# A change to a kernel

A Trainium2 kernel in raw Bass. Each change is traced through the code before it is run; then its result is given, and at the end why.

## The inputs

From the reference program:

~~~python
D_MODEL = 1024
BATCH = 1
SEQ = 1024
DEPTH = 1
DEC_BATCH = 8
DEC_SEQ = 1
PAST_LEN = 1024
PAGE_SIZE = 128
DIL_GROUPS = ((128, 1), (512, 4), (2048, 16))
N_GROUPS = len(DIL_GROUPS)
HEADS_PER_GROUP = 4
ATT_HEADS = N_GROUPS * HEADS_PER_GROUP
ATT_HEAD_DIM = 64
ATT_WIDTH = ATT_HEADS * ATT_HEAD_DIM
ATT_OUT_WIDTH = HEADS_PER_GROUP * ATT_HEAD_DIM
ALIBI_EXP = 8.0
DN_HEADS = 4
DN_HEAD_DIM = 128
DN_WIDTH = DN_HEADS * DN_HEAD_DIM
DN_CONV = 4
DN_CHUNK = 64
DT_MIN = 1e-3
DT_MAX = 1e-1
D_FF = 2816
FFN_CONV = 3
DEEPNORM_ALPHA = (2 * DEPTH) ** 0.25
DEEPNORM_BETA = (8 * DEPTH) ** -0.25
LN_EPS = 1e-5
RMS_EPS = 1e-6
OFF_DN_QKV = 3 * ATT_WIDTH
OFF_DN_Z = OFF_DN_QKV + 3 * DN_WIDTH
OFF_DN_BETA = OFF_DN_Z + DN_WIDTH
OFF_DN_A = OFF_DN_BETA + DN_HEADS
OFF_GATE = OFF_DN_A + DN_HEADS
IN_WIDTH = OFF_GATE + 2 * D_MODEL
kernel_name = 'hybrid_dilated_attn_gated_deltanet_convffn_deepnorm_step'
~~~

The reference program's inputs, by name, type and shape:

~~~text
x_prompt: float32 [1, 1024, 1024]
x_sample: float32 [8, 1, 1024]
cache_kv_w128: float32 [1, 8, 128, 2, 4, 64]
cache_kv_w512: float32 [1, 8, 512, 2, 4, 64]
cache_kv_w2048: float32 [1, 8, 1024, 2, 4, 64]
state_dn_conv: float32 [1, 8, 3, 1536]
state_dn_S: float32 [1, 8, 4, 128, 128]
state_ffn_conv: float32 [1, 8, 2, 2816]
w_in: float32 [1, 1024, 6408]
w_dn_conv: float32 [1, 4, 1536]
dn_a_log: float32 [1, 4]
dn_dt_bias: float32 [1, 4]
dn_onorm_w: float32 [1, 128]
w_att_out: float32 [1, 256, 1024]
w_dn_out: float32 [1, 512, 1024]
w_o: float32 [1, 1024, 1024]
ln1_g: float32 [1, 1024]
ln1_b: float32 [1, 1024]
w_up: float32 [1, 1024, 5632]
w_ffn_conv: float32 [1, 3, 2816]
b_ffn_conv: float32 [1, 2816]
w_down: float32 [1, 2816, 1024]
ln2_g: float32 [1, 1024]
ln2_b: float32 [1, 1024]
~~~

## The kernel

This version passes the check below. Parts that the changes do not touch are left out, as marked.

~~~python
import numpy as np
import concourse.bass as bass
from concourse import mybir
from contextlib import ExitStack
F32 = mybir.dt.float32
F32R = mybir.dt.float32r
ALU = mybir.AluOpType
ACT = mybir.ActivationFunctionType
AX = mybir.AxisListType
P = 128
D_MODEL, SEQ, SAMPLES = 1024, 1024, 8
D_FF = 2816
# ... lines 13 to 15 left out
DN_H, DN_D = 4, 128
# ... lines 17 to 35 left out
TILES = SEQ // P
PAST = (128, 512, 1024)
SKEYS = (8, 8, 4)
SK = sum(SKEYS)
# ... lines 40 to 59 left out
HB = P // 2
QB = HB // 2
D_TRI, D_NEG, D_ONE, D_LEV, D_IDQ, D_END = np.cumsum([0, P, P, P, 5 * QB, QB]).tolist()
def third(j):
    return slice(j * TW, (j + 1) * TW)
def build(nc, I, O):
    ctx = ExitStack()
    with ctx:
        def sem(name):
            return ctx.enter_context(nc.semaphore(name))
        def held(stack, name, shape, dt=F32):
            return stack.enter_context(nc.sbuf_tensor(name, shape, dt))
        att_scr = nc.dram_tensor("att_scr", [GROUPS, SEQ, HPG * 66], F32).ap()
        dn_scr = nc.dram_tensor("dn_scr", [16, P, TOK], F32).ap()
        g_scr = nc.dram_tensor("g_scr", [TILES, DN_H * P], F32).ap()
# ... lines 75 to 82 left out
        ident = cst[:, C_ID:C_ID + P]
# ... lines 84 to 110 left out
        with middle:
            oh = held(middle, "oh", [P, 6, TOK], F32R)
            ol = held(middle, "ol", [P, 6, TOK], F32R)
            keys = qkv[:, 0:SK // 4, 0:SEQ].rearrange("p t (j e) -> p t j e", e=256)
            vals = qkv[:, 6:6 + SK // 4, 0:SEQ].rearrange("p t (j e) -> p t j e", e=256)
# ... lines 116 to 120 left out
            with ExitStack() as zone:
# ... lines 122 to 124 left out
                ssc = held(zone, "ssc", [P, SK, 4])
                sbias = held(zone, "sbias", [P, SK, 4])
# ... lines 127 to 143 left out
            with part:
# ... lines 145 to 150 left out
                Xw, Loff, Yw = (held(part, n, [P, 4, HB]) for n in ("Xw", "Loff", "Yw"))
                LTq, XTq, Lo32, X, Y = (held(part, n, [P, 4, QB]) for n in ("LTq", "XTq", "Lo32", "X", "Y"))
                Lb = [held(part, f"Lb{n}", [P, 4, QB]) for n in range(2)]
                gT = held(part, "gT", [DN_H * TILES, P])
                qkt = held(part, "qkt", [P, 8, P])
                four = lambda ap: ap.rearrange("p (h k) -> p h k", h=4)
                XTf = four(XT[:])
# ... lines 158 to 186 left out
        B56 = ctx.enter_context(nc.psum_tensor("B56", [P, 2, 512], F32))
# ... lines 188 to 225 left out
        half_set = sem("half_set")
        values_in = sem("values_in")
        ss_ready, rs_ready = sem("ss_ready"), sem("rs_ready")
        cf_pe, cf_dve, cf_act = sem("cf_pe"), sem("cf_dve"), sem("cf_act")
        g_turned, g_stored, g_in = sem("g_turned"), sem("g_stored"), sem("g_in")
        decay_sum, decay_exp, decay_weighted = sem("decay_sum"), sem("decay_exp"), sem("decay_weighted")
        front_done = sem("front_done")
        squared, k_summed, k_rooted = sem("squared"), sem("k_summed"), sem("k_rooted")
        kd_ready, vp_ready, at_ready = sem("kd_ready"), sem("vp_ready"), sem("at_ready")
# ... lines 235 to 242 stand in the diff
        o_squared, o_summed, o_rooted, on_ready, on_done, of_ready, of_high, of_low = (
            sem("o_squared"), sem("o_summed"), sem("o_rooted"), sem("on_ready"), sem("on_done"), sem("of_ready"),
            sem("of_high"), sem("of_low"))
        ae_ready, ae_exp, ao_ready, ao_done, ao_high, ao_low = (
            sem("ae_ready"), sem("ae_exp"), sem("ao_ready"), sem("ao_done"), sem("ao_high"), sem("ao_low"))
# ... lines 248 to 254 stand in the diff
                for half in (0, 1):
                    yield i * 2 + (first + half), half, i
        def peeled(first, count):
            for n in range(first, first + count):
                yield n, n % 2, None
        def after(eng, s, n):
            if not (isinstance(n, int) and n <= 0):
                eng.wait_ge(s, n)
        def bulk(eng):
# ... lines 264 to 309 left out
        QUARTER = [slice(n * QB, (n + 1) * QB) for n in range(4)]
        def quarter_blocks(which=range(4)):
            for h in range(DN_H):
                for n in which:
                    yield h, n, QUARTER[n], slice(h * QB, (h + 1) * QB)
        QUARTERS = 18
        LEVELS = 6
        class Beside:
            def __init__(self, u, par, units, quarter, start_unit):
                self.u, self.par, self.units, self.quarter, self.start_unit, self.c = (
                    u, par, units, quarter, start_unit, 0)
            def run(self, n):
                end = min(self.c + n, QUARTERS * self.units)
                for c in range(self.c, end):
                    x, q = c // QUARTERS, c % QUARTERS
                    if q == 0:
                        self.start_unit(self.u + x, (self.par + x) % 2)
                    self.quarter(self.u + x, (self.par + x) % 2, q // 6, q % 6)
                self.c = end
            def rest(self):
                self.run(QUARTERS * self.units)
        def tiles():
            u = U_GATE + EARLY
# ... lines 333 to 339 stand in the diff
                    yield f, j, 2 * f + j
            for f in range(KT):
                yield f, 2, 2 * KT + f
        MIX_SLICE = 3 * U_MIX
        MIX_USED = 3 * (U_MIX - U_BRANCH)
        MIX_PAIRS = {17: ((0, 0), (0, 1)), 18: ((0, 2),), 19: ((0, 3),), 20: ((1, 0),), 21: ((1, 1),), 22: ((1, 2),)}
        MIX_AFFINE = {19: ((0, 0), (0, 1)), 20: ((0, 2), (0, 3)), 21: ((1, 0),), 22: ((1, 1),), 23: ((1, 2),)}
        def mix_weights(f):
            if f < 2:
                return wh[:, f, :], wl[:, f, :]
# ... lines 350 to 373 left out
        LN_BANKS = ((B34[:, 0, :], B34[:, 1, :]), (B56[:, 0, :], B56[:, 1, :]), (B34[:, 0, :], B34[:, 1, :]))
# ... lines 375 to 382 left out
        def _(sp):
# ... lines 384 to 406 left out
            def turned_out(f, par):
                sp.wait_ge(rows_turned, f + 1)
                for q in range(4):
                    dst = tok_scr[bass.ds(f, 1)].squeeze(0).rearrange("(n t) (q e) -> q t n e", t=QB, e=QB)[q]
                    sp.dma_start(dst, pre[QUARTER[q], par, 3:3 + SEQ].rearrange("t (n e) -> t n e", e=QB)).then_inc(
                        turned_stored[par], 16)
            def cached(n, dst, sems):
                g, t = ((0, 0), (0, 1), (2, 0), (1, 0), (1, 1))[n]
                a = dst is vals
                src = I[f"cache{g}"].rearrange("b (c j d) e -> (b c) j d e", c=16, d=DIL[g][1])
                sp.dma_start(dst[:, n], src[:, 4 * t:4 * t + 4, 0, 256 * a:256 * a + 256]).then_inc(sems, 16)
            for b, par, g, n, prev, kind in blocks_of(sp, next_bias):
                load(b + (U_BLK + 2), par)
                if isinstance(b, int) and b in (2 * BLOCKS + 4, 2 * BLOCKS + 5):
                    sp.wait_ge(kv_stored, 48)
                    for m in ((0, 1) if b == 2 * BLOCKS + 4 else (2, 3, 4)):
                        cached(m, keys, samp_in)
# ... lines 424 to 461 left out
                sp.dma_start(gate_scr[bass.ds(u - U_GATE, 1)].squeeze(0), gth[:, par, :]).then_inc(gate_stored[par], 16)
            def qk_rows(t):
                sp.dma_start(dqk[:, t % 2], dn_scr[0:8, :, t * P:(t + 1) * P].rearrange("f p t -> p f t")).then_inc(
                    dn_in, 16)
            def kq_turned(t):
                sp.dma_start(qkt[:], tok_scr[0:8, t * P:(t + 1) * P, :].rearrange("f t e -> t f e")).then_inc(kq_in, 16)
            def v_turned(t):
                sp.dma_start(dv[:], tok_scr[8:12, t * P:(t + 1) * P, :].rearrange("f t e -> t f e")).then_inc(v_in, 16)
            def decays(t):
# ... lines 471 to 485 stand in the diff
            gate_out(U_GATE + EARLY - 1, (EARLY - 1) % 2)
            for i, u, units in tiles():
                load(u + 2, u % 2)
                if i < TILES:
                    if i > 0:
                        sp.wait_ge(ao_low, i + 1)
                    sp.dma_start(abuf[:].rearrange("p g h c -> p g (h c)"),
                                 att_scr[:, i * P:(i + 1) * P, :].rearrange("g t c -> t g c")).then_inc(att_in, 16)
                if i > 0:
                    after(sp, of_ready, i - 1)
                    sp.dma_start(zin[:], dn_scr[12:16, :, (i - 1) * P:i * P].rearrange("f p t -> p f t")).then_inc(z_in, 16)
                if i + 1 < TILES:
                    sp.wait_ge(decay_weighted, i + 1)
                    decays(i + 1)
# ... lines 500 to 503 left out
                for x in range(1, units):
# ... lines 505 to 509 left out
                gate_out(u + units - 1, (u + units - 1) % 2)
# ... lines 511 to 576 left out
        def _(pool):
# ... lines 578 to 600 left out
            for i, u, units in tiles():
                if i < TILES:
                    norm_root(i)
                for x in range(units):
# ... lines 605 to 649 left out
        def _(pe):
            def products(dst, par, j, ks, x=None, first=True, last=True):
                hi, lo = x or (xh, xl)
                for n, (k, xk) in enumerate(ks):
                    w = slice(k * P, (k + 1) * P)
                    for m, (a, b) in enumerate(((wh, hi), (wl, hi), (wh, lo))):
                        col = b[:, j, xk, :] if hi is hh else b[:, xk, third(j)]
                        ins = nc.tensor.matmul(dst, a[:, par, w], col,
                                               start=first and n == 0 and m == 0,
                                               stop=last and n == len(ks) - 1 and m == 2)
                return ins
            def slice_start(u, par, j, n=KT):
                after(pe, taken, u * 3 + (j - 2))
                pe.wait_ge(w_lo, u + 1)
                return products(U[:, j, 0:TW], par, j, [(k, k) for k in range(n)], last=n == KT)
# ... lines 665 to 668 left out
            ba_bank = (B34[0:16, 0, 0:TW], B34[0:16, 1, 0:TW], B56[0:16, 0, 0:TW])
            for k in range(KT):
                w = slice(k * P, (k + 1) * P)
                first, last = k == 0, k == KT - 1
# ... lines 673 to 683 left out
                for j in range(THIRDS):
                    ins = nc.tensor.matmul(ba_bank[j], wbr[:, k, :], xl[:, k, third(j)], start=False, stop=last)
                if last:
                    ins.then_inc(ba_rows, 1)
                for j in range(THIRDS):
                    ins = nc.tensor.matmul(U[:, j, 0:TW], wh[:, 0, w], xl[:, k, third(j)], start=False, stop=last)
                    if last:
# ... lines 691 to 705 left out
            for b, par, g, n, prev, kind in blocks_of(pe):
# ... lines 707 to 722 left out
                for j in range(2):
                    ins = nc.tensor.transpose(B7[:, j * P:(j + 1) * P], v_st[:, j, :], ident)
# ... lines 725 to 729 left out
                for slot in range(HPG):
                    for part in range(parts):
                        c = ((slot % 2) * 2 + part) * P
                        ins = nc.tensor.transpose(B56[:, slot // 2, c:c + P], pb[:, slot, part, :], ident)
# ... lines 734 to 744 left out
            def start_unit(u, par):
                pe.wait_ge(w_lo, u + 1)
            def quarter(u, par, j, c):
# ... lines 748 to 756 left out
            beside = Beside(U_GATE, 0, EARLY, quarter, start_unit)
# ... lines 758 to 763 left out
            for n in range(18):
                dst = (B34, B56, B7)[n // 8]
                dst = dst[0:SAMPLES, n % 8 // 4, n % 4 * P:(n % 4 + 1) * P] if n < 16 else \
                    B7[0:SAMPLES, (n - 16) * P:(n - 15) * P]
                ins = nc.tensor.matmul(dst, qkv[:, n, SEQ:TOK], ident, start=True, stop=True)
            step(ins)
            beside.run(S_FILLS[0])
# ... lines 771 to 775 left out
            beside.run(S_FILLS[1])
# ... lines 777 to 781 left out
            nc.tensor.matmul(B56[0:DN_H * TILES, 0, 0:P], gall.rearrange("p t h -> p (t h)"), tri, start=True,
                             stop=True).then_inc(cf_pe, 1)
            beside.run(S_FILLS[2])
            pe.wait_ge(g_turned, 1)
            pe.wait_ge(samp_dve, 1)
            nc.tensor.matmul(B7[0:4, 0:P], sm[:, 0, :], ident, start=True, stop=True)
            ins = nc.tensor.matmul(B7[0:4, P:P + SAMPLES], sm[0:SAMPLES, 1, :], ident[0:SAMPLES, 0:SAMPLES],
# ... lines 789 to 791 left out
            step(nc.tensor.matmul(B34[0:SAMPLES, 0, 0:4], sm[0:4, 4:6, :].rearrange("p a c -> p (a c)"),
                                  ident[0:4, 0:4], start=True, stop=True))
            pe.wait_ge(samp_dve, 3)
            step(nc.tensor.matmul(B56[:, 0, 0:4], cst[0:SAMPLES, C_R:C_FOLD], sm[0:SAMPLES, 6, :],
                                  start=True, stop=True))
            beside.run(S_FILLS[3])
# ... lines 798 to 801 left out
            for n in range(3):
                nc.tensor.matmul(B7[0:SAMPLES, 0:256], ident[0:SAMPLES, 0:SAMPLES], self_p[:, n, :], start=False,
                                 stop=n == 2)
            nc.tensor.matmul(B7[0:SAMPLES, 256:260], rt[:], sm[:, 7, :], start=True, stop=False)
            for n in range(3):
                ins = nc.tensor.matmul(B7[0:SAMPLES, 256:260], ident[0:SAMPLES, 0:SAMPLES], self_s[:, n, :],
                                       start=False, stop=n == 2)
            step(ins)
            beside.run(S_FILLS[4])
            pe.wait_ge(samp_dve, 5)
            for n in range(2):
                ins = nc.tensor.matmul(B34[:, 1, n * SAMPLES:(n + 1) * SAMPLES], o8[:, n * P:(n + 1) * P],
                                       ident[0:SAMPLES, 0:SAMPLES], start=True, stop=True)
# ... lines 815 to 817 left out
            def turned(t):
                pe.wait_ge(on_ready, t + 1)
                for h, c in heads:
                    ins = nc.tensor.transpose(B7[:, c], of[:, h, :], ident)
# ... lines 822 to 834 left out
            def updates(t):
                pe.wait_ge(r_ready, t + 1)
                pe.wait_ge(xt_ready, (t + 1) * (LEVELS + 1))
# ... lines 838 to 850 left out
            for i, u, units in tiles():
                beside = Beside(u, u % 2, units, quarter, start_unit)
                f_turn, f_keys, f_mask, f_x, f_level, f_scan = FILLS[units]
                after(pe, xt_ready, i * (LEVELS + 1))
                if i > 1:
                    turned(i - 2)
                if i == TILES:
                    state_read(TILES - 1)
                    beside.run(5)
                    updates(TILES - 1)
                    beside.run(3)
                    outputs(TILES - 1)
                    beside.rest()
                    turned(TILES - 1)
                    break
                beside.run(f_keys)
                pe.wait_ge(dn_in, 16 * i + 16)
                after(pe, o_ready, i - 1)
                pe.wait_ge(ao_low, i + 1)
                for h, c in heads:
                    nc.tensor.matmul(B34[:, 0, c], dqk[:, i % 2, 4 + h, :], dqk[:, i % 2, 4 + h, :], start=True, stop=True)
                    ins = nc.tensor.matmul(B34[:, 1, c], dqk[:, i % 2, 4 + h, :], dqk[:, i % 2, h, :], start=True,
# ... lines 873 to 886 stand in the diff
                    if lv < LEVELS - 2:
                        for h, n, r, c in quarter_blocks():
                            ins = nc.tensor.matmul(B56[r, 1, c], Lb[(lv + 1) % 2][r, h, :], X[r, h, :], start=True,
                                                   stop=True)
                    elif lv == LEVELS - 2:
                        for h, n, r, c in quarter_blocks((0, 2)):
                            ins = nc.tensor.matmul(B56[QUARTER[n + 1], 1, c], Lo32[r, h, :], X[r, h, :], start=True,
                                                   stop=True)
                    else:
                        pe.wait_ge(xt_diag, i * 2 + 1)
                        for h in range(DN_H):
                            ins = nc.tensor.matmul(B56[HI, 1, h * HB:(h + 1) * HB], Loff[LO, h, :], Xw[LO, h, :],
                                                   start=True, stop=True)
                    ins.then_inc(y_done, 1)
                    if i > 0 and lv in (1, 3, 4):
                        if lv == 1:
                            beside.run(f_level[lv])
                        (state_read, updates, outputs)[lv // 2 if lv < 4 else 2](i - 1)
                    if lv == 5:
                        beside.run(f_level[lv])
                        pe.wait_ge(ao_ready, i + 1)
                        pe.wait_ge(s_ready, i + 1)
                        for n in range(2):
                            ins = nc.tensor.transpose(B34[:, 0, n * P:(n + 1) * P], ao[:].rearrange(
                                "p h e -> p (h e)")[:, n * P:(n + 1) * P], ident)
                        ins.then_inc(ao_done, 1)
                    if lv not in (1, 5) or i == 0 and lv == 1:
                        beside.run(f_level[lv] + (2 if i == 0 and lv in (1, 3, 4) else 0))
                    pe.wait_ge(y_taken, i * LEVELS + (lv + 1))
                    pe.wait_ge(xt_ready, i * (LEVELS + 1) + (lv + 1))
# ... lines 917 to 925 stand in the diff
                        for h, n, r, c in quarter_blocks((1,)):
                            ins = nc.tensor.matmul(B56[r, 0, c], XTq[r, h, :], Y[r, h, :], start=True, stop=True)
                        ins.then_inc(z_done, 1)
                        for h, n, r, c in quarter_blocks((1, 3)):
                            ins = nc.tensor.matmul(B7[QUARTER[n - 1], c], Y[r, h, :], XTq[r, h, :], start=True, stop=True)
                    else:
                        for h in range(DN_H):
                            ins = nc.tensor.matmul(B7[LO, h * HB:(h + 1) * HB], Yw[HI, h, :], XTf[HI, h, HB:P],
                                                   start=True, stop=True)
                    ins.then_inc(zt_done, 1)
                beside.rest()
            beside = Beside(U_BRANCH - BESIDE_SAMPLES, (U_BRANCH - BESIDE_SAMPLES) % 2, BESIDE_SAMPLES, quarter, start_unit)
            beside.run(12)
# ... lines 939 to 942 left out
            beside.run(3)
# ... lines 944 to 946 left out
            beside.run(3)
            pe.wait_ge(rs_ready, 1)
            nc.tensor.matmul(B34[:, 1, 64:128], s64[0:64, 1, 0:1].to_broadcast([64, P]), ident[0:64, 0:64], start=True,
                             stop=True).then_inc(ds_pe, 1)
            beside.run(5)
# ... lines 952 to 960 left out
            for n in range(8):
                h, b0 = n // 2, n % 2 * 4
                pe.wait_ge(ds_scaled, n + 1)
                bank = B56[:, n % 2, :]
# ... lines 965 to 973 left out
            beside.run(2)
            sample_out(7).then_inc(ds_o, 1)
            beside.run(2)
            pe.wait_ge(ds_act, 3)
            nc.tensor.matmul(B34[0:32, 1, 0:1], s64[:, 0, 0:32], one, start=True, stop=True).then_inc(ds_pe, 1)
            beside.run(3)
            pe.wait_ge(rs_ready, 2)
            nc.tensor.matmul(B34[:, 1, 64:96], s64[0:32, 1, 1:2].to_broadcast([32, P]), ident[0:32, 0:32], start=True,
                             stop=True).then_inc(ds_pe, 1)
            beside.rest()
            dbank = (B34[:, 0, :], B34[:, 1, :], B56[:, 0, :])
# ... lines 985 to 1011 left out
            def ln_spread(ln, j):
                pe.wait_ge(ln_root, ln * THIRDS + j + 1)
                for w in range(SPOTS):
                    ins = nc.tensor.matmul(spread[j][1][:, w * SPOT:(w + 1) * SPOT],
                                           lst[0:SPOT, j, 8 + w:9 + w].to_broadcast([SPOT, P]), ident[0:SPOT, 0:SPOT],
# ... lines 1017 to 1022 left out
            def last_later(u, n, before, last, count, read=None):
                pe.wait_ge(w_lo, u + 1)
                for j in range(THIRDS):
# ... lines 1026 to 1028 left out
                    products(U[:, j, 0:TW], 0, j, [(k, k) for k in range(n - 1)], (xh, xl), last=False)
                pe.wait_ge(last, count)
# ... lines 1031 to 1033 left out
            def mix_products(f, j, s, ks, first=True, last=True):
                a, b = mix_weights(f)
                for k in ks:
                    c = slice(k * P, (k + 1) * P)
                    for m, (w, x) in enumerate(((a, xh), (b, xh), (a, xl))):
                        ins = nc.tensor.matmul(U[:, s % 3, 0:TW], w[:, c], x[:, k, third(j)],
                                               start=first and k == ks[0] and m == 0, stop=last and k == ks[-1] and m == 2)
                return ins
            for f, j, s in mix_slices():
                pe.wait_ge(used, MIX_USED + s - 2)
                pe.wait_ge(w_lo, U_MIX + f + 1)
                if s < 2:
                    mix_products(f, j, s, range(KT - 1), last=False)
# ... lines 1047 to 1054 left out
                if beside:
                    mix_products(f, j, s, range(4), last=False)
# ... lines 1057 to 1061 left out
            def ffn_slice(dst, par, j, ks, first=True, last=True):
                ins = products(dst, par, j, all_k[ks], (hh, hl), first, last)
                if last:
                    ins.then_inc(slice_done, 1)
            def first_tile():
                pe.wait_ge(w_lo, U_FFN + 1)
                for j in range(THIRDS):
# ... lines 1069 to 1082 left out
                    ffn_slice(OPEN_B[j], 1, j, slice(0, 5), last=False)
# ... lines 1084 to 1132 left out
        def _(act):
# ... lines 1134 to 1137 left out
            def high(u, par):
                act.wait_ge(w_in[par], (u - par) * 8 + 16)
                after(act, slice_done, u * 3 - 3)
                nc.scalar.activation(wh[:, par, :], stage[:, par, :], ACT.Copy).then_inc(w_hi, 1)
            def take(u, j, dst):
                act.wait_ge(slice_done, u * 3 + (j + 1))
                nc.scalar.activation(dst, U[:, j, 0:TW], ACT.Copy).then_inc(taken, 1)
            high(0, 0)
            for i, (a, b) in enumerate(X_PIECES):
                act.wait_ge(x_in[i], 16)
                for k in range(a, b):
                    nc.scalar.activation(xh[:, k, :], xraw[:, k, :], ACT.Copy).then_inc(x_hi, 1)
                if i == 0:
                    act.wait_ge(wba_in, 16)
                    nc.scalar.activation(wbr[:, :, 0:8], wba[:], ACT.Copy).then_inc(wba_split, 1)
# ... lines 1153 to 1166 left out
            for b, par, g, n, prev, kind in blocks_of(act):
# ... lines 1168 to 1182 left out
                nc.scalar.activation(vtok[:, par, :], B7[:, 0:256], ACT.Copy).then_inc(v_taken, 1)
# ... lines 1184 to 1194 left out
                if parts == 2:
                    src, dst = B56[:, :, :], pts[:].rearrange("p (a c) k -> p a (c k)", a=2)
                else:
                    src = B56[:].rearrange("p a (c t k) -> p a c t k", t=2, k=P)[:, :, :, 0, :]
                    dst = pts[:].rearrange("p (a c t) k -> p a c t k", a=2, t=2)[:, :, :, 0, :]
                nc.scalar.activation(dst, src, ACT.Copy).then_inc(pt_taken, 1)
# ... lines 1201 to 1214 left out
            def start_unit(u, par):
                high(u + 1, 1 - par)
            def quarter(u, par, j, c):
# ... lines 1218 to 1222 left out
            beside = Beside(U_GATE, 0, EARLY, quarter, start_unit)
# ... lines 1224 to 1227 left out
            nc.scalar.activation(flat[:, 0:1024], B34[0:SAMPLES, :, :], ACT.Copy)
            nc.scalar.activation(flat[:, 1024:2048], B56[0:SAMPLES, :, :], ACT.Copy)
            nc.scalar.activation(flat[:, 2048:2304], B7[0:SAMPLES, 0:256], ACT.Copy).then_inc(samp_act, 1)
            act.wait_ge(samp_act, 1)
            nc.scalar.activation(sq[:, :, 0, :], sq[:, :, 0, :], ACT.Copy, scale=HD ** -0.5).then_inc(samp_act, 1)
            beside.run(S_FILLS[0])
            act.wait_ge(samp_pe, 2)
            nc.scalar.activation(qb[:, 0:2, :], B34[:, 0, :], ACT.Copy)
            nc.scalar.activation(qb[:, 2, :], B34[:, 1, 0:256], ACT.Copy).then_inc(samp_act, 1)
            beside.run(S_FILLS[1])
            act.wait_ge(cf_pe, 1)
            nc.scalar.activation(gT[:], B56[0:DN_H * TILES, 0, 0:P], ACT.Copy).then_inc(g_turned, 1)
# ... lines 1240 to 1243 left out
            nc.scalar.activation(onh[:], cst[:, C_ON:C_ON + 1], ACT.Copy, scale=0.5).then_inc(cf_act, 1)
            beside.run(S_FILLS[2])
# ... lines 1246 to 1248 left out
            nc.scalar.activation(ssc[:], ssc[:], ACT.Exp)
            nc.scalar.activation(self_s[:], self_s[:], ACT.Exp).then_inc(samp_act, 1)
            def decay_of(t):
                act.wait_ge(decay_sum, t + 1)
                for h in range(DN_H):
                    ins = nc.scalar.activation(ET[:, h, :], ET[:, h, :], ACT.Exp,
                                               bias=cf[:, 4, t * DN_H + h:t * DN_H + h + 1])
                ins.then_inc(decay_exp, 1)
            def squares(t):
# ... lines 1258 to 1266 stand in the diff
            nc.scalar.activation(oh[:, 0:2, SEQ:TOK], osp, ACT.Copy).then_inc(ao_high, 1)
            act.wait_ge(samp_dve, 5)
            squares(0)
            beside.rest()
            def decayed_out(t):
                act.wait_ge(ks_done, t + 1)
                after(act, of_low, t)
                for h in range(DN_H):
                    ins = nc.scalar.activation(of[:, h, :], B34[:, 1, h * P:(h + 1) * P], ACT.Identity, bias=0.0,
                                               scale=cf[:, 1, t * DN_H + h:t * DN_H + h + 1])
                ins.then_inc(qs_taken, 1)
            def update_of(t):
                act.wait_ge(u_done, t + 1)
                nc.scalar.activation(us[:], B34[:, 0, :], ACT.Copy, scale=-1.0).then_inc(u_taken, 1)
# ... lines 1281 to 1286 left out
            def value_sides(t):
                act.wait_ge(k_rooted, t + 1)
                act.wait_ge(v_in, 16 * t + 16)
                for h in range(DN_H):
                    ins = nc.scalar.activation(vp[:, t % 2, h, :], dv[:, h, :], ACT.Identity, bias=0.0,
                                               scale=rn[:, 2, h:h + 1])
                ins.then_inc(vp_ready, 1)
            def out_squares(t):
                act.wait_ge(o_ready, t + 1)
                nc.scalar.activation(sqq[:], of[:], ACT.Square).then_inc(o_squared, 1)
# ... lines 1297 to 1304 stand in the diff
                    decayed_out(TILES - 1)
                    beside.run(5)
                    update_of(TILES - 1)
                    beside.run(3)
                    out_squares(TILES - 1)
                    beside.rest()
                    out_high(TILES - 1)
                    break
                if i > 1:
# ... lines 1314 to 1321 stand in the diff
                    if lv < LEVELS - 1:
                        nc.scalar.activation(Y[:], four(B56[:, 1, 0:4 * QB]), ACT.Copy).then_inc(y_taken, 1)
                    else:
                        nc.scalar.activation(Yw[HI], four(B56[HI, 1, 0:4 * HB]), ACT.Copy).then_inc(y_taken, 1)
                    if lv == LEVELS - 2:
                        act.wait_ge(x_added, i * (LEVELS - 1) + lv)
                        act.wait_ge(xt_ready, i * (LEVELS + 1) + (lv + 1))
                        after(act, u_done, i)
                        for n in range(2):
                            nc.scalar.activation(Xw[QUARTER[n], :, n * QB:(n + 1) * QB], X[QUARTER[n]], ACT.Copy)
                        for n in (2, 3):
                            ins = nc.scalar.activation(XTf[QUARTER[n], :, n * QB:(n + 1) * QB], XTq[QUARTER[n]], ACT.Copy)
                        ins.then_inc(xt_diag, 1)
                        for n in (0, 1):
                            ins = nc.scalar.activation(XTf[QUARTER[n], :, n * QB:(n + 1) * QB], XTq[QUARTER[n]], ACT.Copy)
                        ins.then_inc(xt_diag, 1)
                    if i > 0 and lv == 1:
                        decayed_out(i - 1)
                    if i > 0 and lv == 3:
                        update_of(i - 1)
                    beside.run(f_level[lv] + (2 if i == 0 and lv in (1, 3, 4) else 0))
                    if lv == 0:
                        act.wait_ge(ae_ready, i + 1)
                        nc.scalar.activation(amx[:, 1:4, :], amx[:, 1:4, :], ACT.Exp).then_inc(ae_exp, 1)
                    if lv == 2:
                        key_sides(i)
# ... lines 1348 to 1353 stand in the diff
                act.wait_ge(ao_done, i + 1)
                nc.scalar.activation(oh[:, 0:2, i * P:(i + 1) * P], B34[:, 0, 0:256].rearrange(
                    "p (n k) -> p n k", n=2), ACT.Copy).then_inc(ao_high, 1)
                if i + 1 < TILES:
                    squares(i + 1)
                beside.rest()
            beside = Beside(U_BRANCH - BESIDE_SAMPLES, (U_BRANCH - BESIDE_SAMPLES) % 2, BESIDE_SAMPLES, quarter, start_unit)
            beside.run(12)
            nc.scalar.activation(babuf[0:SAMPLES, 6, TILES, :], babuf[0:SAMPLES, 1, TILES, :], ACT.Exp).then_inc(
                ds_act, 1)
            beside.run(3)
# ... lines 1365 to 1367 left out
            beside.run(10)
# ... lines 1369 to 1372 left out
            nc.scalar.activation(oh[:, 2:6, SEQ:TOK], sof[:], ACT.Copy).then_inc(of_high, 1)
            def merge_high(f):
                for j in range(THIRDS):
                    act.wait_ge(merged, f * 3 + (j + 1))
                    nc.scalar.activation(xh[:, bass.ds(f, 1), third(j)].squeeze(1), cc[:, third(j)], ACT.Copy,
# ... lines 1378 to 1385 left out
            def affine(ln, j, q):
# ... lines 1387 to 1392 left out
                if ln == 0:
                    act.wait_ge(ln_aff, j * PAIRS + q + 1)
                    act.wait_ge(slice_done, MIX_SLICE + 2 * KT + 4 + 2 * j)
                    nc.scalar.activation(hh[:, j, two(q), :], acc[:, two(q), third(j)], ACT.Copy).then_inc(h_high, 1)
            def mix_high(f):
                act.wait_ge(w_in[f % 2], (U_MIX + f - f % 2) * 8 + 16)
                nc.scalar.activation(mix_weights(f)[0], stage[:, f % 2, :], ACT.Copy).then_inc(w_hi, 1)
            def ffn_high(n):
                act.wait_ge(w_in[n], U_FFN * 8 + 16)
                act.wait_ge(slice_done, MIX_SLICE + 2 * KT + n + 1)
                nc.scalar.activation(wh[:, n, :], stage[:, n, :], ACT.Copy).then_inc(w_hi, 1)
# ... lines 1404 to 1415 left out
            def open_copy(j):
                act.wait_ge(slice_done, U_FFN * 3 + 2 * j + 1)
                nc.scalar.activation(ab[:, 2 + j * TW:2 + (j + 1) * TW], OPEN_A[j], ACT.Copy).then_inc(a_taken, 1)
# ... lines 1419 to 1424 left out
            for n, f0, u0, before in pieces():
                for p, par, i in ffn_tiles(act, f0, n):
# ... lines 1427 to 1430 left out
                    for j in range(0 if opening(f0, p) else THIRDS):
                        act.wait_ge(slice_done, u * 3 + (j + 1))
                        nc.scalar.activation(ab[:, 2 + j * TW:2 + (j + 1) * TW], U[:, j, 0:TW], ACT.Copy).then_inc(
# ... lines 1434 to 1439 left out
                    for j in range(THIRDS):
                        act.wait_ge(f_prod, F * 3 + (THIRDS + j + 1))
                        nc.scalar.activation(xh[:, bass.ds(p, 1), third(j)].squeeze(1), cc[:, third(j)],
                                             ACT.Copy).then_inc(f_high, 1)
# ... lines 1444 to 1448 left out
            for u in range(U_LAST + 1, UNITS):
# ... lines 1450 to 1455 left out
                nc.scalar.activation(dwh[:, n, :], src, ACT.Copy).then_inc(w_hi, 1)
# ... lines 1457 to 1466 left out
        def _(dve):
# ... lines 1468 to 1479 left out
            for j in range(THIRDS):
                src = (B34[0:16, 0, 0:TW], B34[0:16, 1, 0:TW], B56[0:16, 0, 0:TW])[j]
# ... lines 1482 to 1582 left out
            st.link(nc.vector.tensor_reduce(self_s[:], self_p[:].rearrange("b g (h e) -> b g h e", e=HD), AX.X, ALU.add))
# ... lines 1584 to 1590 left out
            for n, (t, m) in enumerate(CACHED):
# ... lines 1592 to 1594 left out
                st.link(nc.vector.tensor_reduce(scores(t, m), sixteen(k), AX.X, ALU.add))
                if n == 0:
                    dve.wait_ge(cf_act, 1)
                    st.link(nc.vector.tensor_copy(cf[:, 0, 0:32], B7[:, 0:32]))
                    nc.vector.tensor_tensor(cf[:, 3, 0:32], B7[:, 32:64], cf[:, 0, 0:32], ALU.subtract).then_inc(cf_dve, 1)
                    nc.vector.tensor_scalar(cf[:, 4, 0:32], cf[:, 0, 0:32], -1.0, None, ALU.mult).then_inc(cf_dve, 1)
            st.link(nc.vector.tensor_tensor(ssc[:], ssc[:], sbias[:], ALU.add))
            nc.vector.tensor_reduce(sm[0:SAMPLES, 1, :], self_s[:].rearrange("b g h -> b h g"), AX.X, ALU.max)
            mark(nc.vector.tensor_reduce(sm[:, 0, :], ssc[:].rearrange("p k h -> p h k"), AX.X, ALU.max))
            same = lambda ap: ap.unsqueeze(1).to_broadcast([P, DN_H, P])
# ... lines 1605 to 1611 stand in the diff
            st.link(nc.vector.tensor_reduce(m48, B7[0:4, 0:P].rearrange("p (b c) -> p b c", c=16), AX.X, ALU.max))
            mark(nc.vector.tensor_tensor(n48, B7[0:4, P:P + SAMPLES], m48, ALU.max))
            dve.wait_ge(samp_pe, 4)
            mark(nc.vector.tensor_copy(sm[0:SAMPLES, 6, :], B34[0:SAMPLES, 0, 0:4]))
            dve.wait_ge(samp_pe, 5)
            dve.wait_ge(samp_dve, 3)
            st.link(nc.vector.tensor_copy(sm[:, 8, :], B56[:, 0, 0:4]))
            st.link(nc.vector.tensor_tensor(ssc[:], ssc[:], sm[:, 8, :].unsqueeze(1).to_broadcast([P, SK, 4]),
                                            ALU.subtract))
            st.link(nc.vector.tensor_tensor(self_s[:], self_s[:], sm[0:SAMPLES, 6, :].unsqueeze(1).to_broadcast(
                [SAMPLES, 3, 4]), ALU.subtract))
            assert st.n == SMALL_S
            dve.wait_ge(samp_act, 4)
            dve.wait_ge(values_in, 16 * 3)
            st.link(nc.vector.tensor_reduce(sm[:, 7, :], ssc[:].rearrange("p k h -> p h k"), AX.X, ALU.add))
            for n, (t, m) in enumerate(CACHED):
                v = sixteen(vals[:, t:t + m])
                st.link(nc.vector.tensor_tensor(v, v, wide(scores(t, m), HD), ALU.mult))
                st.link(nc.vector.tensor_reduce(og[:, n, :], vals[:, t:t + m].rearrange("p t j e -> p e t j"), AX.XY,
                                                ALU.add))
# ... lines 1632 to 1637 stand in the diff
                                         B7[0:SAMPLES, 0:256].rearrange("b (h e) -> b h e", e=HD),
                                         sm[0:SAMPLES, 9, :].unsqueeze(2).to_broadcast([SAMPLES, 4, HD]), ALU.mult))
            dve.wait_ge(ao_high, 1)
            nc.vector.tensor_tensor(ol[:, 0:2, SEQ:TOK], B34[:, 1, 0:2 * SAMPLES].rearrange("p (n b) -> p n b", n=2),
                                    oh[:, 0:2, SEQ:TOK].bitcast(F32), ALU.subtract).then_inc(ao_low, 1)
            dve.wait_ge(ao_low, 1)
            nc.vector.memset(XT[:], 0.0)
            nc.vector.memset(Xw[LO], 0.0)
            nc.vector.memset(S[:], 0.0).then_inc(s_ready, 1)
            dve.wait_ge(cf_act, 3)
# ... lines 1648 to 1652 left out
            fourth = lambda c: dcst[:, c:c + QB].unsqueeze(1).to_broadcast([P, DN_H, QB])
            lev = lambda n: fourth(D_LEV + n * QB)
# ... lines 1655 to 1658 left out
            def key_norms(t):
                dve.wait_ge(squared, t * 2 + 1)
                dn.link(nc.vector.tensor_reduce(small(0), sqk[:], AX.X, ALU.add))
# ... lines 1662 to 1665 left out
            def query_norms(t):
                dve.wait_ge(squared, t * 2 + 2)
                dn.link(nc.vector.tensor_reduce(small(5), qkt[:, 0:4, :], AX.X, ALU.add))
                dn.link(nc.vector.tensor_scalar(small(6 + t % 2), small(5), 4.0 * DN_D * RMS_EPS,
                                                4.0 * DN_D * RMS_EPS * RMS_EPS, ALU.mult, ALU.add))
            def masks(t):
                eg, ekd = coefs(t)[1], coefs(t)[3]
                dve.wait_ge(decay_exp, t + 1)
                nc.vector.tensor_tensor(small(11), small(4), ekd, ALU.mult)
                nc.vector.tensor_tensor(Ew[:], ET[:], per_head(small(4)), ALU.mult).then_inc(decay_weighted, 1)
                if t > 1:
                    out_gated(t - 2)
                dve.wait_ge(decay_weighted, t + 1)
                dve.wait_ge(front_done, t + 1)
                for r in QUARTER:
                    ins = nc.vector.tensor_tensor(LTq[r], LT4[r, :, r], Ew[r, :, r], ALU.mult)
                dn.link(ins)
# ... lines 1683 to 1688 stand in the diff
            def late_masks(t):
                nc.vector.scalar_tensor_tensor(Loff[LO], LT4[LO, :, HB:P], -1.0, Ew[LO, :, HB:P], ALU.mult, ALU.mult)
                nc.vector.tensor_tensor(heads4(ATm[:, t % 2]), AT4, Ew[:], ALU.mult).then_inc(at_ready, 1)
            def residual(t):
                eg = coefs(t)[1]
                dve.wait_ge(ks_done, t + 1)
                dve.wait_ge(vp_ready, t + 1)
                dn.link(nc.vector.tensor_tensor(heads4(us[:]), LT4, per_head(eg), ALU.mult))
                nc.vector.tensor_tensor(heads4(us[:]), heads4(us[:]), vp[:, t % 2], ALU.subtract).then_inc(r_ready, 1)
            def decayed_state(t):
# ... lines 1699 to 1705 left out
            def out_norms(t):
                dve.wait_ge(o_squared, t + 1)
                dn.link(nc.vector.tensor_reduce(small(8), sqq[:], AX.X, ALU.add))
# ... lines 1709 to 1722 left out
            for i, _, _ in tiles():
# ... lines 1724 to 1732 left out
                    out_gated(TILES - 1)
                    out_low(TILES - 1)
                    break
                if i > 1:
                    out_scaled(i - 2)
                masks(i)
                for lv in range(LEVELS):
                    if lv + 2 < LEVELS - 1:
                        after(dve, y_done, i * LEVELS + lv)
# ... lines 1742 to 1757 stand in the diff
                            r = QUARTER[n]
                            ins = nc.vector.tensor_copy(XTf[r, :, (n + 1) * QB:(n + 2) * QB], four(B7[r, 0:4 * QB]))
                        ins.then_inc(xt_ready, 1)
                    else:
                        after(dve, u_done, i)
                        nc.vector.tensor_copy(XTf[LO, :, HB:P], four(B7[LO, 0:4 * HB])).then_inc(xt_ready, 1)
                    if lv == 0:
                        if i > 1:
                            out_low(i - 2)
                        dve.wait_ge(att_in, i * 16 + 16)
# ... lines 1768 to 1774 left out
                    if lv == 2:
# ... lines 1776 to 1780 left out
                        if i + 1 < TILES:
                            decay_rows(i + 1)
# ... lines 1783 to 1803 left out
            eye8 = ident[0:SAMPLES, 0:SAMPLES].unsqueeze(2).to_broadcast([SAMPLES, SAMPLES, DN_H])
# ... lines 1805 to 1824 left out
            def decayed(n):
# ... lines 1826 to 1828 left out
                nc.vector.tensor_tensor(sdv[:, n % 2], same(ident), by(5, 0), ALU.mult).then_inc(ds_scaled, 1)
            decayed(0)
            for n in range(8):
# ... lines 1832 to 1835 left out
                st.link(nc.vector.tensor_tensor(sdv[:, n % 2], heads4(B56[:, n % 2, :]), by(4, 32), ALU.mult))
# ... lines 1837 to 1850 left out
            dbank = (B34[:, 0, :], B34[:, 1, :], B56[:, 0, :])
# ... lines 1852 to 1977 left out
def layout(x):
# ... lines 1979 to 2049 left out
    sbias, k0 = np.zeros((P, SK, 4), f), 0
# ... lines 2051 to 2061 left out
    r, c = q % QB, np.arange(QB)[None]
    for i in range(5):
        n = 1 << i
        dc[:, D_LEV + i * QB:D_LEV + (i + 1) * QB] = -1.0 * ((r // (2 * n) == c // (2 * n)) & (c // n % 2 == 1) & (r // n % 2 == 0))
# ... lines 2066 to 2095 left out
    ins = {name[3:]: nc.dram_tensor(name, a.shape, mybir.dt.from_np(a.dtype), kind="ExternalInput").ap()
           for name, a in arrays.items()}
# ... lines 2098 to 2102 left out
~~~

## The check

Each version is built for the chip and then run in the instruction-level simulator with its race detector on. The run must end, and the outputs must be finite and agree with the reference within bounds. A version can fail by a data race, a semaphore race, a deadlock, NaN or inf, wrong values, a read of memory that it has not written, or a refusal by the build. The simulator fills memory that was never written with NaN and refuses most reads of bytes that still belong to an earlier tile. The race detector takes semaphore waits and drains, with what follows from them, as order. Queue order serves between TensorE's matmuls and transposes, except in the row-tile case below; on another engine it does not order a compute instruction's write after an earlier compute instruction's read, whatever the distance. It also counts as data races, when nothing orders them, two engines on one PSUM bank and 32-partition quadrant, reads included; two matmuls from different row tiles of one tiling mode into one bank and quadrant; and two Pool instructions in which different Q7 cores both read or both write the same 16 partitions, the cores being counted from each operand's start partition. A wait on an engine's compute instruction covers its earlier compute instructions. Most reads of SBUF or PSUM bytes last written under another tensor's name are refused, padding included.

## Change 1, to the kernel above

~~~diff
--- before.py
+++ after.py
@@ -235,8 +235,8 @@
         rows_turned, kq_in, v_in = sem("rows_turned"), sem("kq_in"), sem("v_in")
         turned_stored = [sem("turned_stored0"), sem("turned_stored1")]
         lb_ready, xt_ready, xt_diag = sem("lb_ready"), sem("xt_ready"), sem("xt_diag")
-        x_done, x_taken, y_done, y_taken, z_done, x_added, zt_done = (
-            sem("x_done"), sem("x_taken"), sem("y_done"), sem("y_taken"), sem("z_done"), sem("x_added"), sem("zt_done"))
+        x_turned, y_done, y_taken, z_done, x_added, zt_done = (
+            sem("x_turned"), sem("y_done"), sem("y_taken"), sem("z_done"), sem("x_added"), sem("zt_done"))
         ks_done, r_ready, qs_taken, u_done, u_taken, od_done, o_ready, s_ready = (
             sem("ks_done"), sem("r_ready"), sem("qs_taken"), sem("u_done"), sem("u_taken"), sem("od_done"),
             sem("o_ready"), sem("s_ready"))
@@ -248,7 +248,7 @@
         gate_stored, dn_step, shifted, state_stored = (
             [sem("gate_stored0"), sem("gate_stored1")], sem("dn_step"), sem("shifted"), sem("state_stored"))
         GT = (0, 12, 6)
-        S_FILLS = (5, 3, 21, 27, 4)
+        S_FILLS = (5, 3, 21, 33, 4)
         ALL_QKV = 3 * U_DN
         def pairs(eng, first, count):
             with eng.Fori(0, count // 2) as i:
@@ -333,7 +333,7 @@
             for i, n in enumerate(BESIDE_TILE):
                 yield i, u, n
                 u += n
-        FILLS = {1: (0, 0, 4, 1, (2, 0, 2, 0, 0, 2), 2), 2: (0, 0, 8, 2, (2, 1, 2, 1, 1, 3), 4)}
+        FILLS = {1: (0, 0, 4, 0, (2, 0, 2, 2, 0, 2), 2), 2: (0, 0, 8, 0, (3, 1, 3, 2, 1, 3), 4)}
         def mix_slices():
             for f in range(KT):
                 for j in (0, 1):
@@ -471,15 +471,17 @@
                 sp.dma_start(ET[:].rearrange("p h q -> p (h q)"), g_scr[t:t + 1, :].to_broadcast([P, DN_H * P])).then_inc(
                     g_in, 16)
             load(U_GATE + 2, 0)
-            for n in range(SK // 4):
+            for n in range(2):
                 cached(n, vals, values_in)
+            sp.wait_ge(g_turned, 1)
+            sp.dma_start(g_scr.rearrange("t (h q) -> (t h) q", h=DN_H), gT[:]).then_inc(g_stored, 16)
+            for n in range(2, SK // 4):
+                cached(n, vals, values_in)
+            sp.wait_ge(g_stored, 16)
+            decays(0)
             kq_turned(0)
             qk_rows(0)
             v_turned(0)
-            sp.wait_ge(g_turned, 1)
-            sp.dma_start(g_scr.rearrange("t (h q) -> (t h) q", h=DN_H), gT[:]).then_inc(g_stored, 16)
-            sp.wait_ge(g_stored, 16)
-            decays(0)
             for x in range(EARLY - 1):
                 load(U_GATE + 3 + x, (x + 1) % 2)
                 gate_out(U_GATE + x, x % 2)
@@ -873,14 +875,10 @@
                                            stop=True)
                 ins.then_inc(front_done, 1)
                 beside.run(f_mask)
-                pe.wait_ge(xt_ready, i * (LEVELS + 1) + 1)
-                for h, n, r, c in quarter_blocks():
-                    ins = nc.tensor.matmul(B56[r, 0, c], XTq[r, h, :], ident[r, r], start=True, stop=True)
-                ins.then_inc(x_done, 1)
                 beside.run(f_x)
                 for lv in range(LEVELS):
                     if lv == 0:
-                        pe.wait_ge(x_taken, i + 1)
+                        pe.wait_ge(x_turned, i + 1)
                         pe.wait_ge(lb_ready, i + 1)
                     else:
                         pe.wait_ge(x_added, i * (LEVELS - 1) + lv)
@@ -917,9 +915,6 @@
                     if lv == 0:
                         after(pe, of_ready, i - 1)
                     if lv < LEVELS - 2:
-                        for h, n, r, c in quarter_blocks():
-                            ins = nc.tensor.matmul(B56[r, 0, c], XTq[r, h, :], Y[r, h, :], start=True, stop=True)
-                        ins.then_inc(z_done, 1)
                         for h, n, r, c in quarter_blocks():
                             ins = nc.tensor.matmul(B7[r, c], Y[r, h, :], XTq[r, h, :], start=True, stop=True)
                     elif lv == LEVELS - 2:
@@ -1258,9 +1253,9 @@
                 act.wait_ge(kq_in, 16 * t + 16)
                 nc.scalar.activation(sqk[:], qkt[:, 4:8, :], ACT.Square, scale=0.5).then_inc(squared, 1)
                 nc.scalar.activation(qkt[:, 0:4, :], qkt[:, 0:4, :], ACT.Square, scale=0.5).then_inc(squared, 1)
+            beside.run(S_FILLS[3])
             act.wait_ge(cf_dve, 2)
             decay_of(0)
-            beside.run(S_FILLS[3])
             beside.run(S_FILLS[4])
             act.wait_ge(samp_pe, 7)
             osp = B34[:, 1, 0:2 * SAMPLES].rearrange("p (n b) -> p n b", n=2)
@@ -1297,8 +1292,14 @@
             def out_high(t):
                 act.wait_ge(of_ready, t + 1)
                 nc.scalar.activation(oh[:, 2:6, t * P:(t + 1) * P], of[:], ACT.Copy).then_inc(of_high, 1)
+            def start_unless_last(last):
+                def start(u, par):
+                    if u != last:
+                        start_unit(u, par)
+                return start
             for i, u, units in tiles():
-                beside = Beside(u, u % 2, units, quarter, start_unit)
+                last = u + units - 1
+                beside = Beside(u, u % 2, units, quarter, start_unless_last(last if i < TILES else None))
                 f_turn, f_keys, f_mask, f_x, f_level, f_scan = FILLS[units]
                 if i == TILES:
                     out_high(TILES - 2)
@@ -1314,8 +1315,6 @@
                     out_high(i - 2)
                 beside.run(f_keys)
                 beside.run(f_mask)
-                act.wait_ge(x_done, i + 1)
-                nc.scalar.activation(X[:], four(B56[:, 0, 0:4 * QB]), ACT.Copy).then_inc(x_taken, 1)
                 beside.run(f_x)
                 for lv in range(LEVELS):
                     act.wait_ge(y_done, i * LEVELS + (lv + 1))
@@ -1348,6 +1347,8 @@
                     if lv == 3 and i + 1 < TILES:
                         decay_of(i + 1)
                     if lv == 4:
+                        start_unit(last, last % 2)
+                    if lv == 5:
                         value_sides(i)
                 if i > 0:
                     out_squares(i - 1)
@@ -1605,7 +1606,6 @@
             def decay_rows(t):
                 dve.wait_ge(g_in, 16 * t + 16)
                 nc.vector.tensor_tensor(ET[:], ET[:], same(dcst[:, D_NEG:D_NEG + P]), ALU.add).then_inc(decay_sum, 1)
-            decay_rows(0)
             dve.wait_ge(samp_pe, 3)
             m48 = sm[0:4, 2:4, :].rearrange("p a c -> p (a c)")
             n48 = sm[0:4, 4:6, :].rearrange("p a c -> p (a c)")
@@ -1632,6 +1632,7 @@
             mark(nc.vector.tensor_tensor(self_p[:].rearrange("b g (h e) -> b g h e", e=HD),
                                          sq[:, :, 2, :].rearrange("b g (h e) -> b g h e", e=HD),
                                          wide(self_s[:], HD), ALU.mult))
+            decay_rows(0)
             dve.wait_ge(samp_pe, 6)
             st.link(nc.vector.reciprocal(sm[0:SAMPLES, 9, :], B7[0:SAMPLES, 256:260]))
             mark(nc.vector.tensor_tensor(o8.rearrange("b (h e) -> b h e", e=HD),
@@ -1683,6 +1684,9 @@
                 dn.link(nc.vector.tensor_tensor(XTq[:], LTq[:], lev(0), ALU.mult))
                 nc.vector.tensor_tensor(XTq[:], XTq[:], fourth(D_IDQ), ALU.add).then_inc(xt_ready, 1)
                 nc.vector.tensor_tensor(Lb[1][:], LTq[:], lev(1), ALU.mult).then_inc(lb_ready, 1)
+                dve.wait_ge(xt_ready, t * (LEVELS + 1) + 1)
+                nc.vector.transpose(X[:].rearrange("p h k -> p (h k)"), XTq[:].rearrange("p h k -> p (h k)")).then_inc(
+                    x_turned, 1)
                 for n in (0, 2):
                     r, c = QUARTER[n], QUARTER[n + 1]
                     nc.vector.scalar_tensor_tensor(Lo32[r], LT4[r, :, c], -1.0, Ew[r, :, c], ALU.mult, ALU.mult)
@@ -1742,16 +1746,16 @@
                         dn.link(nc.vector.tensor_tensor(Lb[lv % 2][:], LTq[:], lev(lv + 2), ALU.mult))
                     if lv == 0:
                         late_masks(i)
-                    if lv < LEVELS - 1:
-                        dve.wait_ge(z_done, i * (LEVELS - 1) + (lv + 1))
-                        if lv < LEVELS - 2:
-                            nc.vector.tensor_tensor(X[:], X[:], four(B56[:, 0, 0:4 * QB]), ALU.add).then_inc(x_added, 1)
-                        else:
-                            r = QUARTER[1]
-                            nc.vector.tensor_copy(Xw[r, :, 0:QB], four(B56[r, 0, 0:4 * QB])).then_inc(x_added, 1)
+                    if lv == LEVELS - 2:
+                        dve.wait_ge(z_done, i + 1)
+                        r = QUARTER[1]
+                        nc.vector.tensor_copy(Xw[r, :, 0:QB], four(B56[r, 0, 0:4 * QB])).then_inc(x_added, 1)
                     dve.wait_ge(zt_done, i * LEVELS + (lv + 1))
                     if lv < LEVELS - 2:
                         nc.vector.tensor_tensor(XTq[:], XTq[:], four(B7[:, 0:4 * QB]), ALU.add).then_inc(xt_ready, 1)
+                        dve.wait_ge(xt_ready, i * (LEVELS + 1) + (lv + 2))
+                        nc.vector.transpose(X[:].rearrange("p h k -> p (h k)"),
+                                            XTq[:].rearrange("p h k -> p (h k)")).then_inc(x_added, 1)
                     elif lv == LEVELS - 2:
                         after(dve, u_done, i)
                         for n in (0, 2):
~~~

### Trace

1. Hunks in order.
 - Semaphores: `x_done`, `x_taken` go, `x_turned` comes.
 - `S_FILLS[3]` goes from 27 to 33; `FILLS` is redistributed.
 - SP: value loads 0 and 1, then the `g_scr` store, loads 2 to 4, `decays(0)`, then `kq_turned`, `qk_rows`, `v_turned`.
 - PE: the identity products into B56 bank 0 go, as do the `z_done` products of levels 0 to 3.
 - ACT: `decay_of(0)` follows the fill; the last unit's `start_unit` moves to level 4; the X copy goes; `value_sides` moves to level 5.
 - DVE: `decay_rows(0)` moves from before `samp_pe` 3 to after the `self_p` product; X comes from `nc.vector.transpose`; the level adds into X go; `z_done` is awaited once per tile.

2. Is the new X the old X? The old one was `XTq[r, h, :]` against `ident[r, r]`, the transpose of each 32 x 32 block. X and XTq are [128, 4, 32], flattened to [128, 128]. The Trainium skill's VectorE page says a VectorE transpose turns 32 x 32 blocks independently, SBUF to SBUF, so each (quadrant, head) block turns in place. At a level the old code added XTq^T Y to X; the new XTq is XTq + Y^T XTq, whose transpose is X + XTq^T Y. The values agree.

3. Are the transposes ordered against their input? XTq is written with `then_inc(xt_ready, 1)`. Per tile there is one such increment in `masks`, four at levels 0 to 3, one at level 4 and one at level 5: seven, equal to LEVELS + 1. Tile 0 waits for 1, then 2, 3, 4, 5 at levels 0 to 3; tile 3 waits for 22, then 23 to 26. Each wait covers the DVE write just made. Closed.

4. Is X overwritten too early? The level transpose follows `dve.wait_ge(zt_done, i * LEVELS + (lv + 1))`; those products come after the `y_done` products that read X, on PE. Before the next tile, ACT's level 4 reads of X precede its first `xt_diag` increment, PE waits `xt_diag, i * 2 + 1` at level 5, and DVE waits that level's `zt_done`. Closed by that chain.

5. Do the counts still meet? `x_added` gets four transposes and one Xw copy, five per tile; PE waits i * 5 + lv. `z_done` gets one per tile at level 4, and DVE waits i + 1: 1, 4, 8 on tiles 0, 3, 7. `x_turned` gets one per tile, and PE waits i + 1. These balance.

6. Does a B56 conflict appear? Bank 0 in the tile loop now holds only the level 4 product in quadrant 1, read by DVE after `z_done`. Bank 1 keeps its Y products, ACT reads and `y_taken` wait. Removing `x_taken` takes no bank 1 order away, because the previous tile's `y_taken` wait precedes the next write.

7. Can the deferred `start_unit(last, last % 2)` hang? It calls `high(last + 1, ...)`, which waits `slice_done` at last * 3. With two units that means all 18 quarters of the first. PE's fills are 8 + 0, then 3, 3, 3, 4, 3 with the 2 that tile 0 adds at levels 1, 3 and 4, making 24 by level 4, and PE runs them before its level 4 `y_taken` wait. ACT has also run 24 by then. With one unit the previous tile's `beside.rest()` suffices. The staged weight comes from a load issued at this tile's start or earlier. The Pool lines are left out; the printed lines show no cycle.

8. Does moving `value_sides(i)` break `rn` or `dv`? ACT still issues it before `squares(i + 1)`, whose `squared` gates the next key norms; `vp_ready` is wanted by the next tile's residual. The SP lines after `decays(i + 1)` are left out, but the printed ACT order shows no wait on their result before level 5.

9. Does the startup still move? ACT raises `g_turned` before `beside.run(S_FILLS[2])`; SP stores, waits `g_stored` 16 and issues `decays(0)`. DVE reaches `decay_rows(0)` after `samp_act` 4, which ACT raises before its fill of 33. `decay_of(0)` then waits `decay_sum` 1. PE's fill has the same count. No cycle is visible.

10. What orders the value loads before their reads? SP's two loops issue 2 + 3 = 5 loads, since SK is 20, and each raises `values_in` by 16, for 80. DVE waits only `dve.wait_ge(values_in, 16 * 3)`, then reads `vals[:, t:t + m]` for every group and multiplies it in place. 48 is not 80, so what covered loads 3 and 4 before the change?

11. Resolving that count: the old SP order was all five loads, `g_scr` store, `sp.wait_ge(g_stored, 16)`, `decays(0)`. The old DVE ran `decay_rows(0)`, with `dve.wait_ge(g_in, 16 * t + 16)`, ahead of the value reads. Load, store and decay DMA have slowest dimensions of 128 or 32, so each can use 16 engines. The DMA page says a semaphore increment lands only after every earlier write from that SDMA engine. So `g_stored` 16, and `g_in` after it, carried all five loads. The 48 was too low but covered by the earlier wait.

12. Does any cover remain? `decay_rows(0)` now stands after the `self_p` product, hence after the `vals` loop. Loads 2 to 4 also come after the `g_scr` store, so `g_stored` would no longer cover them. Before the loop DVE has `samp_pe` 3 to 5, `samp_act` 4 and `values_in` 48.

13. Could `samp_act` 4 carry it indirectly? ACT has then run 5 + 3 + 21 = 29 quarters. Its `start_unit` calls fall at quarters 0 and 18, asking for weights U_GATE + 1 and U_GATE + 2; `load(U_GATE + 2, 0)` is issued before the first value load. The first later load, U_GATE + 3, is wanted at quarter 36. PE's `samp_pe` 5 comes at the same 29 quarters. No printed wait on a DMA issued after loads 3 and 4 precedes the loop.

14. Consequence: at 48, taken in queue order, only loads 0, 1 and 2 are covered. Tiles 3 and 4 of `vals` (group 1's second half or group 2, by the CACHED slots) are written by DMA and read and rewritten by DVE with nothing between. The Trainium skill adds that DMAs in flight on one semaphore may fill a count out of turn, so a semaphore race is a neighbouring reading. In time the loads may well have landed, since 21 fills separate them, so the values could come out right while the detector still finds the accesses unordered.

15. Weighing: the transpose, counts, reuse of X and deferred weight split all close on printed lines. The one fault is the value-cache read under a wait of 48 where 80 is raised, uncovered by moving `decay_rows(0)`; it holds on every schedule as a missing order. The forecast is a data race on `vals`, with a semaphore race on `values_in` next in likelihood.

Verdict before the run: it fails with a data race (chance of passing: 17 in 100).

### Result

The version failed with a semaphore race.

~~~text
SemaphoreRace: DVE (I-13226) waits for semaphore $194 values_in >= 48, which can be met by SP (I-479) (incremented it to 16), SP (I-480) (incremented it to 32), SP (I-483) (incremented it to 48) and also by SP (I-483) (incremented it to 48), SP (I-484) (incremented it to 64), SP (I-485) (incremented it to 80): on hardware the wait may pass after either.
~~~

## Trying a fix

Steps 10 to 14 found this. I-479 and I-480 are value loads 0 and 1; I-483 to I-485 are loads 2 to 4, raising `values_in` to 80. DVE's I-13226 waits for only 48. With `decay_rows(0)` moved later, that wait must itself count all five.

~~~diff
--- before.py
+++ after.py
@@ -1623,5 +1623,5 @@
             assert st.n == SMALL_S
             dve.wait_ge(samp_act, 4)
-            dve.wait_ge(values_in, 16 * 3)
+            dve.wait_ge(values_in, 16 * (SK // 4))
             st.link(nc.vector.tensor_reduce(sm[:, 7, :], ssc[:].rearrange("p k h -> p h k"), AX.X, ALU.add))
             for n, (t, m) in enumerate(CACHED):
~~~

At 80, the sum of all increments, no other set of loads can meet the wait, and every tile of `vals` has landed before DVE reads it. Loads 3 and 4 follow load 2 on SP without a further wait, so the higher count adds no printed cycle. The transposes and the other counts balance on printed lines. What remains is a second fault in left-out Pool or SP lines around the deferred `start_unit`; passing looks likely. Chance of passing: 83 in 100.

The patched version passed the check.

The run confirms that a wait for all five value loads removes the fault; the patched version was not run on a chip. The patch cures it, since 80 is the total raised. It gives up letting DVE start on the `sm[:, 7, :]` sum and the first `vals` groups while loads 3 and 4 are still in flight. The change's other hunks passed together and were not tested alone.

## Why change 1 failed

The deciding rule comes from the message: different increments may meet one wait. The Trainium skill's DMA page supports it, as DMAs in flight sharing a semaphore can fill a count out of turn. Before the change, DVE's earlier `g_in` wait, behind the `g_scr` store, most likely protected the low count. A chip is exposed too; whether stale data would really occur is not run.

The trace in hindsight. Step 14 went wrong in its choice. It found the right line and wrote that 48, "taken in queue order, only loads 0, 1 and 2 are covered", then put the semaphore race aside as "a neighbouring reading". Queue order was assumed for DMA completions, although the same step cites the skill's warning that increments of DMAs in flight may fill a count out of turn. The wait stands before the loop's reads of `vals`, and the run reported the race at the wait. Step 15 repeated the wrong ranking.

Step 14 also misnamed the tiles: by `cached`, tiles 3 and 4 both belong to group 1, and group 2 is tile 2. The second fault that the try allowed for, in the left-out lines, did not show in the patched version's run.

To carry over. When a move takes away the wait that covered DMA loads counted on one semaphore, compare the waited count with the total raised; a load that the count leaves out is a semaphore race at the wait itself unless its increment is ordered after the wait, or after the increments that the wait counted, and loads in flight together have neither order.
